# A change to a kernel

A Trainium2 kernel in raw Bass. Each change is traced through the code before it is run; then its result is given, and at the end why.

## The inputs

From the reference program:

~~~python
D_MODEL = 1024
BATCH = 1
SEQ = 512
DEPTH = 1
DEC_BATCH = 8
DEC_SEQ = 4
PAST_LEN = 1024
PAGE_SIZE = 128
HEAD_DIM = 64
FOX_HEADS = 8
DSW_HEADS = 8
FOX_W = FOX_HEADS * HEAD_DIM
DSW_W = DSW_HEADS * HEAD_DIM
DSW_WINDOWS = (128, 512, 2048)
DSW_DILATIONS = (1, 4, 16)
DSW_TAPS = DSW_WINDOWS[0] // DSW_DILATIONS[0] + 1
DSW_MAX_WINDOW = max(DSW_WINDOWS)
FFN_HIDDEN = ((8 * D_MODEL + 3 * 256 - 1) // (3 * 256)) * 256
Q_BLOCK = 128
ROPE_THETA = 10000.0
RMS_EPS = 1e-6
SCALE = HEAD_DIM ** -0.5
FORGET_BIAS_BASE = 2.0
IN_SIZES = (FOX_W, FOX_W, FOX_W, FOX_HEADS, DSW_W, DSW_W, DSW_W, D_MODEL, D_MODEL)
IN_COLS = sum(IN_SIZES)
kernel_name = "fox_dilated_window_hybrid_step"
_drawn_inputs = setup_inputs
def setup_inputs(seed: int = 0) -> dict:
    key = jax.random.key(seed)
    ks = iter(jax.random.split(key, 32))
    f32 = jnp.float32
    def nrm(shape, scale=1.0):
        return scale * jax.random.normal(next(ks), shape, f32)
    n_pages = PAST_LEN // PAGE_SIZE
    n_phys = (5 * DEC_BATCH * n_pages + 3) // 4
    win = min(DSW_MAX_WINDOW, PAST_LEN)
    inp = {}
    inp["x_prompt"] = nrm((BATCH, SEQ, D_MODEL))
    inp["x_sample"] = nrm((DEC_BATCH, DEC_SEQ, D_MODEL))
    inp["cache_k_fox"] = nrm((DEPTH, n_phys, PAGE_SIZE, FOX_HEADS, HEAD_DIM))
    inp["cache_v_fox"] = nrm((DEPTH, n_phys, PAGE_SIZE, FOX_HEADS, HEAD_DIM))
    inp["cache_logf_fox"] = jax.nn.log_sigmoid(
        FORGET_BIAS_BASE + 2.0 * jax.random.uniform(next(ks), (DEPTH, n_phys, PAGE_SIZE, FOX_HEADS), f32)
        + nrm((DEPTH, n_phys, PAGE_SIZE, FOX_HEADS), 0.5))
    inp["state_k_dsw"] = nrm((DEPTH, DEC_BATCH, win, DSW_HEADS, HEAD_DIM))
    inp["state_v_dsw"] = nrm((DEPTH, DEC_BATCH, win, DSW_HEADS, HEAD_DIM))
    inp["page_table"] = jax.random.permutation(next(ks), n_phys)[:DEC_BATCH * n_pages].reshape(
        DEC_BATCH, n_pages).astype(jnp.int32)
    inp["norm1_g"] = 1.0 + nrm((DEPTH, D_MODEL), 0.02)
    inp["w_in"] = nrm((DEPTH, D_MODEL, IN_COLS), D_MODEL ** -0.5)
    inp["b_f"] = FORGET_BIAS_BASE + 2.0 * jax.random.uniform(next(ks), (DEPTH, FOX_HEADS), f32)
    inp["q_norm_fox"] = 1.0 + nrm((DEPTH, HEAD_DIM), 0.02)
    inp["k_norm_fox"] = 1.0 + nrm((DEPTH, HEAD_DIM), 0.02)
    inp["q_norm_dsw"] = 1.0 + nrm((DEPTH, HEAD_DIM), 0.02)
    inp["k_norm_dsw"] = 1.0 + nrm((DEPTH, HEAD_DIM), 0.02)
    inp["w_o_fox"] = nrm((DEPTH, FOX_W, D_MODEL), FOX_W ** -0.5)
    inp["w_o_dsw"] = nrm((DEPTH, DSW_W, D_MODEL), DSW_W ** -0.5)
    inp["w_out"] = nrm((DEPTH, D_MODEL, D_MODEL), D_MODEL ** -0.5)
    inp["norm2_g"] = 1.0 + nrm((DEPTH, D_MODEL), 0.02)
    inp["w_gate"] = nrm((DEPTH, D_MODEL, FFN_HIDDEN), D_MODEL ** -0.5)
    inp["w_up"] = nrm((DEPTH, D_MODEL, FFN_HIDDEN), D_MODEL ** -0.5)
    inp["w_down"] = nrm((DEPTH, FFN_HIDDEN, D_MODEL), FFN_HIDDEN ** -0.5)
    return inp
def setup_inputs(seed=0):
    import zlib
    import numpy as np
    out = dict(_drawn_inputs(seed))
    spreads = {}
    factors = {'cache_logf_fox': 3.939,
     'norm1_g': 2.825,
     'q_norm_fox': 8.0,
     'k_norm_fox': 2.821,
     'q_norm_dsw': 8.0,
     'k_norm_dsw': 3.01,
     'norm2_g': 3.91}
    for name, (base, spread) in spreads.items():
        noise = np.random.default_rng([zlib.crc32(name.encode()), seed]).standard_normal(out[name].shape)
        drawn = base * np.exp(spread * noise) if base else spread * noise
        out[name] = __import__('jax').numpy.asarray(drawn.astype(out[name].dtype))
    for name, factor in factors.items():
        out[name] = (out[name] * factor).astype(out[name].dtype)
    return out
~~~

## The kernel

This version passes the check below. Parts that the changes do not touch are left out, as marked.

~~~python
import concourse.bass as bass
from concourse import mybir
from contextlib import ExitStack
D, TP, DB, DS = 1024, 512, 8, 4
TS = DB * DS
T = TP + TS
HALF = T // 2
KT = D // 128
HD, H = 64, 8
W = H * HD
NPAIR = W // 128
FFN, KF = 2816, 22
# ... lines 13 to 16 left out
PT_ = [128, 128, 128, 128, TS]
FOX, DSW = 0, 1
NCH = [NPG + 1, 6]
NALL = NCH[0] + NCH[1]
NKF = 3
KD = KF // 2
PASSES = ((0, 0), (0, 1), (1, 0))
COL_F, COL_G = 3 * W, 3 * W + H + 3 * W
BLOCKS = [W, 0, 3 * W + H + W, 3 * W + H, 2 * W, 3 * W + H + 2 * W]
C_ID, C_MEAN, C_ONE, C_TRI, C_NTRI, C_LC, C_COS, C_SIN, C_DM, C_FM = 0, 128, 256, 384, 512, 1408, 1920, 2240, 2560, 2584
C_END = 2588
def program(nc, x_prompt, x_sample, cache_k, cache_v, cache_lf, state_k, state_v, page_table, norm1_g, w_in, b_f,
# ... lines 29 to 34 left out
    with ctx:
        ctx.enter_context(nc.allow_non_contiguous_dma(reason="small parameter vectors"))
        names = set()
        def sem(name):
            return ctx.enter_context(nc.semaphore(name))
# ... lines 40 to 48 left out
        def put(shape, at=None, part=128):
            n = 1
            for s in shape:
                n *= s
            if at is None:
                at = cur[0]
                cur[0] += n + -n % 8
            assert at + n <= ARENA, (at, n)
            count[0] += 1
            return shaped(nc.alloc_sbuf_tensor_at(f"buffer{count[0]}", [part, n], f32, offset=arena_at + 4 * at)[:, :], shape)
        def put_r(name, shape, at):
            n = 1
            for s in shape:
                n *= s
            assert at + n <= ARENA, (at, n)
            t = nc.alloc_sbuf_tensor_at(name, [128, n], mybir.dt.float32r, offset=arena_at + 4 * at)
            return shaped(t[:, :], shape)
        cp = put([C_END + 4])
        ident = cp[:, C_ID:C_ID + 128]
        mean1 = cp[:, C_MEAN:C_MEAN + 128]
        ones = cp[:, C_ONE:C_ONE + 128]
        tri = cp[:, C_TRI:C_TRI + 128]
        ntri = cp[:, C_NTRI:C_NTRI + 896]
        logc = cp[:, C_LC:C_LC + 512]
        cosr = cp[:, C_COS:C_COS + 320].rearrange("p (t d) -> p t d", d=64)
        sinr = cp[:, C_SIN:C_SIN + 320].rearrange("p (t d) -> p t d", d=64)
        dmask = cp[:, C_DM:C_DM + 24].rearrange("p (c q) -> p c q", q=4)
        fmask = cp[:, C_FM:C_FM + 4]
        SEL = cur[0]
        sel = put([H, 128], part=8)
        onr = put([W], SEL)
        WDr = put([2, KD, 128], C_TRI)
        epsc = put([1])
        gains = put([4, HD])
        g1 = put([KT])
        g2 = put([KT])
# ... lines 85 to 90 stand in the diff
        lfa = put([5, H])
        negcT = put([TP], part=8)
        Qs = put([2, DB, NPAIR, 2, DS])
        mx = put([4, 1])
        mx2 = put([4, 1])
        negm = put([4, 1])
        rs = put([4, 1])
# ... lines 98 to 105 stand in the diff
        rows = put([4, 5, W], Z + 12288)
# ... lines 107 to 123 stand in the diff
        Vf = put([NCH[0], W], Z + 16896)
        Vd = put([NCH[1], W], Z + 21504)
        Kr = put([5, W], Z + 24576)
        Kx = put([4, W], Z + 2048)
        lfp = put([NCH[0], H], Z + 27136)
        cneg = put([NCH[0], H], Z + 27208)
        mp = put([128], Z + 27280)
        mcol = put([1], Z + 27408)
# ... lines 132 to 139 stand in the diff
        std2 = put([T], Z + 32256)
        tmpM = put([2, T], Z + 32800)
        Hhl = put_r("h_split", [2, KF, T], Z + 8192)
        sg = put([2, T], Z + 32128)
        tmpH = put([T], Z + 33216)
        WSD = put_r("wd_split", [2, 2, KD * 128], Z)
        yT = put([2, T], X2at)
        yst = put([2, 5, 128], X2at + 1088)
        bank = [ctx.enter_context(nc.psum_tensor(f"bank{i}", [128, 512], f32)) for i in range(8)]
# ... lines 149 to 154 left out
        xp_v = x_prompt[0].rearrange("(t p) n -> p t n", p=128)
        xs_v = x_sample.rearrange("b s n -> (b s) n")
        win_v = w_in[0].rearrange("(k p) n -> p k n", p=128)
# ... lines 158 to 163 left out
        lfs_v = lf_s[0]
        wof_v = [w[0].rearrange("(k p) n -> p k n", p=128) for w in (w_o_fox, w_o_dsw)]
        wx_v = w_out[0].rearrange("(k p) n -> p k n", p=128)
        wg_v = [w[0].rearrange("(k p) n -> p k n", p=128) for w in (w_gate, w_up)]
        wd_v = w_down[0].rearrange("(k p) n -> p k n", p=128)
# ... lines 169 to 183 stand in the diff
        st_k = sem("rows_stored")
        st_lf = sem("logf_stored")
        sts = sem("sample_rows_stored")
        cT_ps, cT_sb, cb_ps, cb_sb, nd_ok = sem("cT_in_psum"), sem("cT_ready"), sem("c_in_psum"), sem("negc_ready"), sem("ndiag_ready")
        Qs_ok = sem("Qs_ready")
        s_ps, s_mx, s_nm, p_ok, pt_ps, pt_a, pt_v, o_ps, r_ok, a_ok, at_ps, at_ok = [sem("pa_" + s) for s in (
            "scores", "max_step", "negmax", "probs", "probsT_psum", "probsT_act", "probsT_dve", "out_psum", "recip",
            "out_rows", "outT_psum", "outT_ready")]
        vf_in, l_in, vd_in = [sem(s) for s in ("vfox_in", "lfox_in", "vdsw_in")]
        k_in = [sem(f"keys_in{s}") for s in range(NKF + NCH[1])]
        w_in_ = [sem(f"w_in{s}") for s in range(4)]
        wh_ok, wl_ok, prod_ps, g_ok = sem("w_hi"), sem("w_lo"), sem("product_halves"), sem("gate_copied")
        cc_ps, cc_ok = sem("sc_in_psum"), sem("sc_ready")
        kt_ps, kt_a, kt_v, ktq = sem("skT_psum"), sem("skT_act"), sem("skT_dve"), sem("skT_used")
        sc_ps, s1_ok, mp_ok, mt_ps, m_col, dg_ok, mb_ps, sub_ok, sp_ok, sum_ok, so_ps, ri_ok, on_ok, ot_ps, sat_ok = [sem("sa_" + n) for n in (
            "scores", "biased", "chunk_max", "max_T", "max", "max_diag", "max_bc", "shifted", "probs", "sums", "outputs", "recip", "rows", "rows_T", "outT")]
        cpy = sem("state_copied")
        sg_ok, tg_ok, mt_ok, mh_ok, m_ok = sem("gates_sigmoid"), sem("merge_step"), sem("m_whole"), sem("m_hi"), sem("m_ready")
        h_ok = sem("h_ready")
        sil_ok, gm_ok, ht_ok, hh_ok, hid_ok = sem("ffn_sigmoid"), sem("ffn_gate_mul"), sem("hidden_whole"), sem("hidden_hi"), sem("hidden_ready")
        wd_in = [sem(f"wd_in{s}") for s in range(2)]
# ... lines 205 to 225 stand in the diff
            for n in range(12):
                blk, kh = n // 2, n % 2
# ... lines 228 to 233 stand in the diff
            sp.wait_ge(at_ok, 32)
            sp.wait_ge(z_init, 9)
            ring = lambda s: WR[:, s].rearrange("p (k n) -> p k n", n=128)
            def pages(b, first):
                page = [sp.value_load(ptab[0:1, ds(b * NPG + n, 1)], min_val=0, max_val=n_phys - 1) for n in range(NPG)]
                if not first:
                    sp.wait_ge(cc_ps, b)
# ... lines 241 to 245 left out
                sp.dma_start(ring(0), win_v[:, :, ds(COL_G + b * 256, 128)]).then_inc(w_in_[0], 32)
                def keys(ch, src, rows=128):
                    sp.dma_start(key_rows(ch)[0:rows], src).then_inc(k_in[key_slot(ch)], 16)
                for ch in range(NCH[0]):
                    if not (first and ch < NKF):
                        sp.wait_ge(kt_ps, b * NALL + (ch - NKF + 1 if ch >= NKF else ch - 8))
# ... lines 252 to 255 left out
                for n in range(4):
                    if not first:
                        sp.wait_ge(kt_ps, b * NALL - NCH[1] + n + 1)
                    keys(NCH[0] + n, sk_v[ds(b, 1), 512 + 128 * n:640 + 128 * n].rearrange("a g n -> (a g) n"))
                if not first:
                    sp.wait_ge(kt_ps, b * NALL)
# ... lines 262 to 265 left out
                sp.dma_start(ring(1), win_v[:, :, ds(COL_G + b * 256 + 128, 128)]).then_inc(w_in_[1], 32)
# ... lines 267 to 280 left out
            for m in range(8):
                if m < 2:
                    sp.wait_ge(wl_ok, 16 + m - 1)
                elif m < 4:
                    sp.wait_ge(kt_ps, DB * NALL)
# ... lines 286 to 296 left out
            sp.wait_ge(sat_ok, 4 * DB)
            for b in range(5, DB):
                shift(b)
            for n in range(16):
                m, kh = n // 2, n % 2
                if n >= 2:
                    sp.wait_ge(dl_ok, n - 1)
                sp.dma_start(WDr[:, kh], wd_v[:, KD * kh:KD * kh + KD, m * 128:(m + 1) * 128]).then_inc(wd_in[kh], 16)
            sp.wait_ge(cpy, 16 * 2 * DB)
            sp.wait_ge(st_k, 16 * 4)
            sp.wait_ge(st_lf, 16)
            sp.wait_ge(sts, 16 * 5)
        @block.gpsimd
        def _(pool):
            nc.gpsimd.memset(epsc, EPS).then_inc(eps_ok, 1)
# ... lines 312 to 317 stand in the diff
            for blk, out_p, out_s in ((0, kfp_v, kfs_v), (2, kdp_v, kds_v)):
                pool.wait_ge(row_ok, 5 * blk + 5)
                pool.dma_start(out_p, rows[:, blk, 0:4, :]).then_inc(st_k, 16)
                if blk == 0:
                    pool.dma_start(out_s.rearrange("b s n -> (b s) n"), rows[0:TS, blk, 4, :]).then_inc(sts, 16)
                else:
                    pool.dma_start(out_s[:, PAST - DS:PAST, :], rows[0:TS, blk, 4, :]).then_inc(sts, 16)
            for k, out_p, out_s in ((0, vfp_v, vfs_v), (1, vdp_v, vds_v)):
                pool.wait_ge(z_used, 5 * (4 + k) + 5)
                pool.dma_start(out_p, vrows[:, 0:4, k * W:(k + 1) * W]).then_inc(st_k, 16)
                if k == 0:
                    pool.dma_start(out_s.rearrange("b s n -> (b s) n"), vrows[0:TS, 4, k * W:(k + 1) * W]).then_inc(sts, 16)
                else:
                    pool.dma_start(out_s[:, PAST - DS:PAST, :], vrows[0:TS, 4, k * W:(k + 1) * W]).then_inc(sts, 16)
# ... lines 332 to 334 left out
            for k in range(2):
                for j in range(2):
                    nc.gpsimd.tensor_copy(Qs[64 * j:64 * j + 64, k, :, :, j, :],
                                          qkT[64 * j:64 * j + 64, 8 + 4 * k:12 + 4 * k, TP:T].rearrange("p c (b q) -> p b c q", q=DS)).then_inc(Qs_ok, 1)
            pool.wait_ge(Qs_ok, 4)
            for h in range(H):
                pool.wait_ge(cb_sb, h + 1)
                nc.gpsimd.tensor_tensor(ndiag[:, h], negc[:, h].rearrange("p (c n) -> p c n", n=128),
                                        tri.rearrange("p (a n) -> p a n", a=1).to_broadcast([128, 4, 128]), ALU.add).then_inc(nd_ok, 1)
            pool.wait_ge(at_ok, 32)
            nc.gpsimd.memset(mp, 0.0).then_inc(z_init, 1)
            nc.gpsimd.memset(onr, 0.0).then_inc(z_init, 1)
            for t in (Vf, lfp):
# ... lines 348 to 361 stand in the diff
                    nc.scalar.activation(dst[:, hf * HALF:(hf + 1) * HALF], bank[6 + hf][:, 0:HALF], ACT.Sqrt, bias=epsc).then_inc(ok, 1)
            def hi(dst, src, whole, n, done):
                act.wait_ge(whole, n)
                nc.scalar.copy(dst, src).then_inc(done, 1)
            def wq_hi(n):
                act.wait_ge(wq_in[n % 2], 16 * (n // 2) + 16)
# ... lines 368 to 392 stand in the diff
                    nc.scalar.activation(sq[0:P, t % 2, 0:W], rows[0:P, blk, t, :], ACT.Square).then_inc(zs_ok, 1)
                wq_hi(2 * blk + 3)
                act.wait_ge(zs_sum, 5 * blk + 5)
                nc.scalar.activation(ssum[:, blk], ssum[:, blk], ACT.Sqrt, bias=epsc, scale=1.0 / HD).then_inc(zs_std, 1)
# ... lines 397 to 409 stand in the diff
            nc.scalar.copy(negcT[0:8], bank[6][0:8, :]).then_inc(cT_sb, 1)
            for u in range(0, 16, 2):
                blk, c = u // 4, u % 4
                dst = qkT[:, 8 * (blk % 2) + 4 * (blk // 2) + c]
                sc = 1.0 if blk % 2 == 0 else HD ** -0.5
                act.wait_ge(tr_ps, u + 1)
                b0 = 2 * (u % 3)
                nc.scalar.activation(dst[:, 0:TP], bank[b0][:, :], ACT.Copy, scale=sc)
                nc.scalar.activation(dst[:, TP:T], bank[b0 + 1][:, 0:TS], ACT.Copy, scale=sc).then_inc(tr_a, 1)
            act.wait_ge(st_k, 16 * 4)
            act.wait_ge(sts, 16 * 5)
            for h in range(H):
                act.wait_ge(cb_ps, h + 1)
                nc.scalar.copy(negc[:, h], bank[6 + h % 2][:, :]).then_inc(cb_sb, 1)
            def outT(p, i):
                n = 4 * p + i
                act.wait_ge(at_ps, n + 1)
                nc.scalar.copy(AT[:, p // 4, p % 4, i * 128:(i + 1) * 128],
                               bank[6 + i % 2][:, 0:128]).then_inc(at_ok, 1)
            def step(p, u, first=False, last=False):
                if not last:
# ... lines 431 to 433 left out
                    nc.scalar.activation(PP[:, u % 2, 0:N], PP[:, u % 2, 0:N], ACT.Exp, bias=negm[:, u % 4],
                                         accum_out=rs[:, u % 4]).then_inc(p_ok, 1)
                if (u - 1) % 2 == 0 and not (first and u < 1):
                    N = 128 * ((u - 1) // 2 + 1)
                    act.wait_ge(pt_ps, 8 * p + u)
                    nc.scalar.copy(PTs[:, 0, 0:N], bank[2][:, 0:N]).then_inc(pt_a, 1)
# ... lines 440 to 447 left out
            def w_hi(c, s, first=False, gates=False):
# ... lines 449 to 454 left out
                nc.scalar.copy(WS[:, s % 2, 0], WR[:, s]).then_inc(wh_ok, 1)
            def gate(b, s, hf):
                act.wait_ge(prod_ps, 4 * b + 2 * s + hf + 1)
                act.wait_ge(c_in, 16)
                nc.scalar.copy(zg[:, ds(2 * b + s, 1), hf * HALF:(hf + 1) * HALF].rearrange("p a n -> p (a n)"),
                               bank[6 + hf][:, 0:HALF]).then_inc(g_ok, 1)
            act.wait_ge(z_init, 9)
            def keysT(b, ch):
                act.wait_ge(kt_ps, b * NALL + ch + 1)
                nc.scalar.copy(KTs[:, ch % 3], bank[TB[ch % 3]][:, :]).then_inc(kt_a, 1)
            def batch(b, first=False, last=False):
# ... lines 466 to 474 left out
                nc.scalar.activation(S1, S1, ACT.Exp).then_inc(sp_ok, 1)
# ... lines 476 to 483 left out
            for ch in range(0, NALL, 2):
                keysT(0, ch)
            batch(0, first=True)
            with act.Fori(1, DB - 1) as b:
                batch(b)
            batch(DB - 1, last=True)
            w_hi(17, 1)
# ... lines 491 to 498 stand in the diff
                hi(X2[:, 0, m], tmpM[:, m % 2], mt_ok, m + 1, mh_ok)
            for c in range(26, 34):
                w_hi(c, c % 4)
            for m in range(8):
# ... lines 503 to 505 left out
                nc.scalar.activation(sq2[:, m % 2], xT[:, m], ACT.Square).then_inc(sq2_ok, 1)
            stds(sq2_used, std2_ok, std2)
            for k in range(KT):
                hi(X2[:, 0, k], tmpM[:, k % 2], ut_ok, k + 1, uh_ok)
            def d_hi(n):
# ... lines 511 to 516 left out
                nc.scalar.copy(WSD[:, s, 0], WDr[:, s].rearrange("p k n -> p (k n)")).then_inc(dh_ok, 1)
            def silu(m, s, last=False):
# ... lines 519 to 525 left out
                act.wait_ge(c_in, 16)
                nc.scalar.copy(Hhl[:, 0, ds(m, 1)].rearrange("p a n -> p (a n)"), tmpH).then_inc(hh_ok, 1)
# ... lines 528 to 536 left out
            def yrows(m, s, warm):
# ... lines 538 to 540 left out
                nc.scalar.copy(yst[:, s, 0:4, :], bank[4 + 2 * s][:, :].rearrange("p (t n) -> p t n", n=128))
                nc.scalar.copy(yst[0:TS, s, 4, :], bank[5 + 2 * s][0:TS, 0:128]).then_inc(yst_ok, 1)
                act.wait_ge(yst_ok, m + 1)
                act.dma_start(yp_v[:, :, ds(m * 128, 128)], yst[:, s, 0:4, :]).then_inc(y_st[s], 16)
                act.dma_start(ys_v[:, ds(m * 128, 128)], yst[0:TS, s, 4, :]).then_inc(y_st[s], 16)
# ... lines 546 to 549 left out
                if m >= 1:
                    yrows(m - 1, (m - 1) % 2, m >= 3)
            yrows(7, 1, True)
            for s in range(2):
                act.wait_ge(y_st[s], 32 * 4)
# ... lines 555 to 564 stand in the diff
            def scaled(std, rok, ok, g, src, sdt, tmp, whole_ok, hi_ok):
                dve.wait_ge(std, 2)
                V.reciprocal(sdt, sdt).then_inc(rok, 1)
                dve.wait_ge(rok, 1)
                for k in range(KT + 1):
                    if k < KT:
                        if k >= 2:
                            dve.wait_ge(ok, k - 1)
# ... lines 573 to 597 stand in the diff
                    P = PT_[t]
                    dve.wait_ge(zs_ok, 5 * blk + t + 1)
                    V.reduce_sum(ssum[0:P, blk, t, :], sq[0:P, t % 2, 0:W].rearrange("p (h d) -> p h d", d=HD), AX.X).then_inc(zs_sum, 1)
                wq_lo(2 * blk + 3)
                dve.wait_ge(zs_std, blk + 1)
                V.reciprocal(ssum[:, blk], ssum[:, blk]).then_inc(zs_inv, 1)
                dve.wait_ge(zs_inv, blk + 1)
                n = i0
                for t in range(5):
                    P = PT_[t]
                    r = rows[0:P, blk, t, :].rearrange("p (h d) -> p h d", d=HD)
                    inv = ssum[0:P, blk, t, :].rearrange("p (h e) -> p h e", e=1)
                    g = gains[0:P, blk:blk + 1, :]
                    V.tensor_tensor(r, r, inv.to_broadcast([P, H, HD]), ALU.mult).then_inc(row_s, 1)
                    n = n + 1
                    dve.wait_ge(row_s, n)
                    if not rope:
                        V.tensor_tensor(r, r, g.to_broadcast([P, H, HD]), ALU.mult).then_inc(row_ok, 1)
                        continue
                    V.tensor_tensor(r, r, g.to_broadcast([P, H, HD]), ALU.mult).then_inc(row_s, 1)
                    n = n + 1
                    dve.wait_ge(row_s, n)
                    a, bb = [rt[0:P, e].rearrange("p (h d) -> p h d", d=HD) for e in range(2)]
                    V.tensor_tensor(a, r, cosr[0:P, t:t + 1, :].to_broadcast([P, H, HD]), ALU.mult).then_inc(row_s, 1)
                    for e in range(2):
                        V.tensor_tensor(bb[:, :, 32 * e:32 * e + 32], r[:, :, 32 - 32 * e:64 - 32 * e],
                                        sinr[0:P, t:t + 1, 32 * e:32 * e + 32].to_broadcast([P, H, 32]), ALU.mult).then_inc(row_s, 1)
                    n = n + 3
                    dve.wait_ge(row_s, n)
                    V.tensor_tensor(r, a, bb, ALU.add).then_inc(row_ok, 1)
                return n
# ... lines 629 to 634 stand in the diff
                blk, c = u // 4, u % 4
                dst = qkT[:, 8 * (blk % 2) + 4 * (blk // 2) + c]
                sc = 1.0 if blk % 2 == 0 else HD ** -0.5
                dve.wait_ge(tr_ps, u + 1)
                b0 = 2 * (u % 3)
                V.tensor_scalar(dst[:, 0:TP], bank[b0][:, :], sc, None, ALU.mult)
                V.tensor_scalar(dst[:, TP:T], bank[b0 + 1][:, 0:TS], sc, None, ALU.mult).then_inc(tr_v, 1)
            dve.wait_ge(nd_ok, H)
            dve.wait_ge(cb_sb, H)
            def step(p, u, kind, first=False, last=False):
                if not last:
# ... lines 646 to 652 left out
                    if kind == FOX:
                        h = 2 * p + j
                        V.tensor_tensor_reduce(PP[:, u % 2, i * 128:N], bank[u % 2][:, i * 128:N],
                                               ndiag[:, h, i, :],
                                               1.0, NEG, ALU.add, ALU.max, mx[:, e]).then_inc(s_mx, 1)
                        mxs = mxs + 1
                        last_mx = mx
                        if i > 0:
                            dve.wait_ge(s_mx, mxs)
                            V.tensor_tensor_reduce(PP[:, u % 2, 0:i * 128], bank[u % 2][:, 0:i * 128],
                                                   negc[:, h, 0:i * 128],
                                                   1.0, mx[:, e], ALU.add, ALU.max, mx2[:, e]).then_inc(s_mx, 1)
                            mxs = mxs + 1
                            last_mx = mx2
                    else:
                        V.tensor_tensor_reduce(PP[:, u % 2, 0:N], bank[u % 2][:, 0:N], logc[:, (3 - i) * 128:512],
                                               1.0, NEG, ALU.add, ALU.max, mx[:, e]).then_inc(s_mx, 1)
# ... lines 670 to 672 left out
                    V.tensor_scalar(negm[:, e], last_mx[:, e], -1.0, None, ALU.mult).then_inc(s_nm, 1)
# ... lines 674 to 678 left out
                if not (first and u < 2):
                    v = (u - 2) % 8
                    n = 8 * p + u - 2
                    V.reciprocal(rinv[:, v % 4], rs[:, v % 4]).then_inc(r_ok, 1)
# ... lines 683 to 686 left out
                    V.tensor_scalar(Arow[:, (v // 2) % 2, 64 * (v % 2):64 * (v % 2) + 64], bank[4 + v % 2][:, 0:HD], rinv[:, v % 4], None, ALU.mult).then_inc(a_ok, 1)
# ... lines 688 to 693 left out
            part = [slice(0, NCH[0]), slice(NCH[0], NALL)]
            def own(k, j):
                at = 32 * k + DS * j
                return bank[4][64 * j:64 * j + 64, :].rearrange("p (c x) -> p c x", x=128)[:, :, at:at + DS]
            def w_lo(c, s):
                dve.wait_ge(wh_ok, c + 1)
                V.tensor_tensor(WS[:, s % 2, 1], WR[:, s], WS[:, s % 2, 0].bitcast(f32), ALU.subtract).then_inc(wl_ok, 1)
# ... lines 701 to 761 left out
            for m in range(8):
# ... lines 763 to 767 left out
                for k in range(2):
                    for hf in range(2):
                        c = slice(hf * HALF, (hf + 1) * HALF)
                        V.tensor_tensor(tg[:, k, c], zg[:, m + 8 * k, c], bank[b0 + 2 * k + hf][:, 0:HALF], ALU.mult).then_inc(tg_ok, 1)
                w_lo(18 + m, (18 + m) % 4)
                dve.wait_ge(tg_ok, 4 * m + 4)
                V.tensor_tensor(tmpM[:, m % 2], tg[:, 0], tg[:, 1], ALU.add).then_inc(mt_ok, 1)
# ... lines 775 to 786 left out
            dve.wait_ge(h_ok, KT)
            scaled(std2_ok, rstd2_ok, u_ok, g2, xT, std2, tmpM, ut_ok, uh_ok)
            def hidden(m, s, last=False):
                b0, c0 = 4 * s, 32 + 2 * m
                dve.wait_ge(sil_ok, 2 * m + 2)
                for hf in range(2):
                    c = slice(hf * HALF, (hf + 1) * HALF)
                    V.tensor_tensor(sg[:, s, c], sg[:, s, c], bank[b0 + hf][:, 0:HALF], ALU.mult).then_inc(gm_ok, 1)
# ... lines 795 to 803 left out
                V.tensor_tensor(Hhl[:, 1, ds(m, 1)].rearrange("p a n -> p (a n)"), tmpH,
                                Hhl[:, 0, ds(m, 1)].rearrange("p a n -> p (a n)").bitcast(f32), ALU.subtract).then_inc(hid_ok, 1)
# ... lines 806 to 816 left out
            for m in range(8):
# ... lines 818 to 823 left out
                for hf in range(2):
                    c = slice(hf * HALF, (hf + 1) * HALF)
                    i = V.tensor_tensor(yT[:, m % 2, c], xT[:, m, c], bank[2 * (m % 2) + hf][:, 0:HALF], ALU.add)
                i.then_inc(y_ok, 1)
        @block.tensor
        def _(pe):
            mm = nc.tensor.matmul
            def halves(banks, w, src, ks, done, first=True, last=True):
                for hf in range(2):
                    for n, (a, b) in enumerate(PASSES):
                        for e, k in enumerate(ks):
                            x = mm(banks[hf][:, 0:HALF], w(a, e), src[:, b, k, hf * HALF:(hf + 1) * HALF],
                                   start=(first and n == 0 and e == 0), stop=(last and n == 2 and e == len(ks) - 1))
# ... lines 837 to 878 stand in the diff
                i = mm(bank[6][0:8, :], lfx[:, j, :], ntri[:, 384 - 128 * j:896 - 128 * j], start=(j == 0), stop=(j == 3))
            i.then_inc(cT_ps, 1)
            for u in range(16):
                blk, c = u // 4, u % 4
                b0 = 2 * (u % 3)
                if c == 0:
                    pe.wait_ge(row_ok, 5 * blk + 5)
                if u == 0:
                    pe.wait_ge(z_used, 30)
                if u >= 3:
                    pe.wait_ge(tr_v if u % 2 == 0 else tr_a, (u - 3) // 2 + 1)
                for t in range(4):
                    nc.tensor.transpose(bank[b0][:, t * 128:(t + 1) * 128], rows[:, blk, t, c * 128:(c + 1) * 128], ident)
                nc.tensor.transpose(bank[b0 + 1][:, 0:TS], rows[0:TS, blk, 4, c * 128:(c + 1) * 128], ident[0:TS, 0:TS]).then_inc(tr_ps, 1)
            pe.wait_ge(cT_sb, 1)
            for h in range(H):
                if h >= 2:
                    pe.wait_ge(cb_sb, h - 1)
                mm(bank[6 + h % 2][:, :], sel[0:8, h, :], negcT[0:8], start=True, stop=True).then_inc(cb_ps, 1)
# ... lines 898 to 932 left out
            def block_out(p, i, first=False):
# ... lines 934 to 936 left out
                nc.tensor.transpose(bank[6 + i % 2][:, 0:128], Arow[:, i % 2, :], ident).then_inc(at_ps, 1)
# ... lines 938 to 1141 left out
def kernel(**inputs):
# ... lines 1143 to 1147 left out
    cpack, selin = constants()
# ... lines 1149 to 1160 left out
~~~

## The check

Each version is built for the chip and then run in the instruction-level simulator with its race detector on. The run must end, and the outputs must be finite and agree with the reference within bounds. A version can fail by a data race, a semaphore race, a deadlock, NaN or inf, wrong values, a read of memory that it has not written, or a refusal by the build. The simulator fills memory that was never written with NaN and refuses most reads of bytes that still belong to an earlier tile. The race detector takes semaphore waits and drains, with what follows from them, as order. Queue order serves between TensorE's matmuls and transposes, except in the row-tile case below; on another engine it does not order a compute instruction's write after an earlier compute instruction's read, whatever the distance. It also counts as data races, when nothing orders them, two engines on one PSUM bank and 32-partition quadrant, reads included; two matmuls from different row tiles of one tiling mode into one bank and quadrant; and two Pool instructions in which different Q7 cores both read or both write the same 16 partitions, the cores being counted from each operand's start partition. A wait on an engine's compute instruction covers its earlier compute instructions. Most reads of SBUF or PSUM bytes last written under another tensor's name are refused, padding included.

## Change 1, to the kernel above

~~~diff
--- before.py
+++ after.py
@@ -85,6 +85,8 @@
         bf = put([H])
         ptab = put([64]).bitcast(i32)
         rstd = put([T])
+        ssq = put([5])
+        rst = put([5])
         ssum = put([4, 5, H])
         lfx = put([5, H])
         lfe = put([5, H])
@@ -98,8 +100,9 @@
         rinv = put([4, 1])
         xT = put([KT, T])
         X2at = cur[0]
-        put([2, KT, T])
-        X2 = put_r("x_split", [2, KT, T], X2at)
+        put([2 * KT * T + 96])
+        X2f = put_r("x_split", [2 * KT * T + 96], X2at)
+        X2 = X2f[:, 0:2 * KT * T].rearrange("p (a k n) -> p a k n", a=2, k=KT)
         Z = cur[0]
         WQ = put([2, 4, W], Z)
         WQs = put_r("wqkv_split", [2, 2, 4, W], Z + 4096)
@@ -107,17 +110,19 @@
         xrow = put([5, D], Z + 12288)
         vrows = put([5, 2 * W], Z + 22528)
         sq = put([2, T], Z + 27648)
+        sqx = put([D], Z + 27648)
         rt = put([2, W], Z + 28736)
         wf = put([KT, H], Z + 29760)
-        wfs = put_r("wf_split", [2, KT, H], Z + 29824)
-        tmpA = put([2, T], Z + 29952)
+        xgs = put([KT, TS], Z + 29824)
+        dgx = put([5, 128], Z + 30080)
+        fT = put([640], Z + 30720, part=8)
         qkT = put([16, T], Z)
         negc = put([H, TP], Z + 12288)
         ndiag = put([H, 4, 128], Z + 16384)
         PP = put([2, TP], Z + 20480)
         PTs = put([2, TP], Z + 21504)
-        Arow = put([2, 128], Z + 27648)
-        AT = put([2, NPAIR, T], Z + 27904)
+        Arow = put([2, 128], Z + 32144)
+        AT = put([2, NPAIR, T], Z + 27792)
         WR = put([4, 1024], Z)
         WS = put_r("w_split", [2, 2, 1024], Z + 4096)
         zg = put([16, T], Z + 8192)
@@ -132,8 +137,8 @@
         dg = put([64], Z + 27416)
         ps_ = put([64], Z + 27480)
         ri = put([1], Z + 27544)
-        KTs = put([3, W], Z + 32256)
-        S1 = put([NALL, 32], Z + 33792)
+        KTs = put([3, W], Z + 32144)
+        S1 = put([NALL, 32], Z + 33680)
         Ahl = put_r("a_split", [2, 2 * NPAIR, T], Z + 16896)
         tg = put([2, T], Z + 25600)
         sq2 = put([2, T], Z + 26688)
@@ -169,15 +174,17 @@
         yp_v = y_p[0].rearrange("(t p) n -> p t n", p=128)
         ys_v = y_s.rearrange("b s n -> (b s) n")
         n_phys = ck_v.shape[0]
-        c_in, x_in, f_in = sem("consts_in"), sem("x_in"), sem("wf_in")
-        xT_ps, xT_sb = sem("xT_in_psum"), sem("xT_ready")
-        sq_ok, sq_used, std_ok, rstd_ok, xn_ok = [sem("n1_" + s) for s in ("squared", "summed", "std", "rstd", "xn_ready")]
+        c_in, id_in, g_in, f_in = sem("consts_in"), sem("ident_in"), sem("norm1_g_in"), sem("wf_in")
+        x_in = [sem(f"x_in{t}") for t in range(5)]
+        xT_ps, xT_sb, xs_ps, xs_ok, xsh_ok = sem("xT_in_psum"), sem("xT_ready"), sem("xsT_in_psum"), sem("xsT_scaled"), sem("xs_hi")
+        ss_ok, std_ok, rst_ok, dgx_ok, rb_ps, rb_ok, xn_ok = [sem("n1_" + s) for s in ("summed", "std", "rstd", "rstd_diag", "rstd_bc_psum", "rstd_bc", "xn_ready")]
+        fT_ps, fT_ok, wfg_ok, pad_ok, zn_ok = sem("fT_in_psum"), sem("fT_copied"), sem("wf_scaled"), sem("pads_zeroed"), sem("gate_normed")
         sq2_ok, sq2_used, std2_ok, rstd2_ok, u_ok = [sem("n2_" + s) for s in ("squared", "summed", "std", "rstd", "u_ready")]
         z_init, eps_ok = sem("zeroed"), sem("eps_laid")
         f_ps, lfx_ok, lfe_ok, lf_ok = sem("f_in_psum"), sem("f_biased"), sem("f_act"), sem("logf_ready")
         wq_in = [sem(f"wqkv_in{s}") for s in range(2)]
-        wqh_ok, wql_ok, wfh_ok, wfl_ok = sem("wqkv_hi"), sem("wqkv_lo"), sem("wf_hi"), sem("wf_lo")
-        xt_ok, xh_ok, ut_ok, uh_ok, ah_ok, al_ok = [sem(n) for n in ("xn_whole", "xn_hi", "u_whole", "u_hi", "a_hi", "a_lo")]
+        wqh_ok, wql_ok = sem("wqkv_hi"), sem("wqkv_lo")
+        xh_ok, ut_ok, uh_ok, ah_ok, al_ok = [sem(n) for n in ("xn_hi", "u_whole", "u_hi", "a_hi", "a_lo")]
         z_ps, z_used = sem("z_in_psum"), sem("z_copied")
         zs_ok, zs_sum, zs_std, zs_inv, row_s, row_ok = [sem("row_" + s) for s in ("squared", "summed", "std", "inverse", "step", "done")]
         tr_ps, tr_a, tr_v = sem("qkT_in_psum"), sem("qkT_copied_act"), sem("qkT_copied_dve")
@@ -205,21 +212,14 @@
         dh_ok, dl_ok = sem("wd_hi"), sem("wd_lo")
         d_ps, y_ok, yt_ps, yst_ok = sem("down_out"), sem("yT_ready"), sem("y_in_psum"), sem("y_rows_ready")
         y_st = [sem(f"y_stored{s}") for s in range(2)]
-        N_CONST = 10
+        N_CONST = 9
         block = ctx.enter_context(nc.Block())
         @block.sync
         def _(sp):
-            sp.dma_start(cp[:, 0:C_END], cpack).then_inc(c_in, 16)
-            sp.dma_start(xrow[:, 0:4, :], xp_v).then_inc(x_in, 16)
-            sp.dma_start(xrow[0:TS, 4, :], xs_v).then_inc(x_in, 16)
-            sp.dma_start(sel[0:8], selin.rearrange("h (a c) -> h a c", c=128)).then_inc(c_in, 16)
-            sp.dma_start(g1, norm1_g[0].rearrange("(k p) -> p k", p=128)).then_inc(c_in, 16)
-            sp.dma_start(g2, norm2_g[0].rearrange("(k p) -> p k", p=128)).then_inc(c_in, 16)
-            for n, g in enumerate((kn_f, qn_f, kn_d, qn_d)):
-                sp.dma_start(gains[:, n, :], g[0:1, :].to_broadcast([128, HD])).then_inc(c_in, 16)
-            sp.dma_start(bf, b_f[0:1, :].to_broadcast([128, H])).then_inc(c_in, 16)
-            sp.dma_start(ptab[0:1, :], page_table.rearrange("b n -> (b n)").rearrange("(a n) -> a n", a=1)).then_inc(c_in, 16)
-            sp.dma_start(wf, win_v[:, :, COL_F:COL_F + H]).then_inc(f_in, 16)
+            sp.dma_start(ident, cpack[:, C_ID:C_ID + 128]).then_inc(id_in, 16)
+            sp.dma_start(xrow[0:TS, 4, :], xs_v).then_inc(x_in[4], 16)
+            for t in range(4):
+                sp.dma_start(xrow[:, t, :], xp_v[:, t, :]).then_inc(x_in[t], 16)
             def shift(b):
                 sp.dma_start(kds_v[b, 0:PAST - DS], sk_v[b, DS:PAST]).then_inc(cpy, 16)
                 sp.dma_start(vds_v[b, 0:PAST - DS], sv_v[b, DS:PAST]).then_inc(cpy, 16)
@@ -228,6 +228,9 @@
                 if n >= 2:
                     sp.wait_ge(wql_ok, n - 1)
                 sp.dma_start(WQ[:, n % 2], win_v[:, 4 * kh:4 * kh + 4, BLOCKS[blk]:BLOCKS[blk] + W]).then_inc(wq_in[n % 2], 16)
+                if n == 1:
+                    sp.dma_start(cp[:, C_MEAN:C_END], cpack[:, C_MEAN:C_END]).then_inc(c_in, 16)
+                    sp.dma_start(wf, win_v[:, :, COL_F:COL_F + H]).then_inc(f_in, 16)
                 if n % 2 and n >= 3:
                     shift(blk - 1)
             sp.wait_ge(sts, 16 * 5)
@@ -312,6 +315,15 @@
             nc.gpsimd.memset(Qs, 0.0).then_inc(z_init, 1)
             nc.gpsimd.memset(lfx, 0.0).then_inc(z_init, 1)
             nc.gpsimd.memset(ssum, 1.0).then_inc(z_init, 1)
+            nc.gpsimd.memset(ssq, 1.0).then_inc(pad_ok, 1)
+            nc.gpsimd.memset(X2f[:, 2 * KT * T:], 0.0).then_inc(pad_ok, 1)
+            nc.gpsimd.memset(fT[0:8], 0.0).then_inc(pad_ok, 1)
+            pool.dma_start(sel[0:8], selin.rearrange("h (a c) -> h a c", c=128)).then_inc(c_in, 16)
+            for n, g in enumerate((kn_f, qn_f, kn_d, qn_d)):
+                pool.dma_start(gains[:, n, :], g[0:1, :].to_broadcast([128, HD])).then_inc(c_in, 16)
+            pool.dma_start(bf, b_f[0:1, :].to_broadcast([128, H])).then_inc(c_in, 16)
+            pool.dma_start(ptab[0:1, :], page_table.rearrange("b n -> (b n)").rearrange("(a n) -> a n", a=1)).then_inc(c_in, 16)
+            pool.dma_start(g2, norm2_g[0].rearrange("(k p) -> p k", p=128)).then_inc(c_in, 16)
             pool.wait_ge(lf_ok, 3)
             pool.dma_start(lf_p[0, 0].rearrange("(t p) h -> p t h", p=128), lfx[:, 0:4, :]).then_inc(st_lf, 16)
             pool.dma_start(lfs_v.rearrange("b s h -> (b s) h"), lfx[0:TS, 4, :]).then_inc(sts, 16)
@@ -348,14 +360,12 @@
                 nc.gpsimd.memset(t[:, NPG, :], 0.0).then_inc(z_init, 1)
             nc.gpsimd.memset(Vd[:, 5, :], 0.0).then_inc(z_init, 1)
             nc.gpsimd.memset(key_rows(NALL - 1), 0.0).then_inc(z_init, 1)
+            pool.wait_ge(rb_ok, 2)
+            for n in range(16):
+                pool.wait_ge(g_ok, 2 * n + 2)
+                nc.gpsimd.tensor_tensor(zg[:, n, :], zg[:, n, :], rstd, ALU.mult).then_inc(zn_ok, 1)
         @block.scalar
         def _(act):
-            def squares(ok, used, inn, src, dst):
-                for k in range(KT):
-                    act.wait_ge(inn, k + 1)
-                    if k >= 2:
-                        act.wait_ge(used, k - 1)
-                    nc.scalar.activation(dst[:, k % 2], src[:, k], ACT.Square).then_inc(ok, 1)
             def stds(used, ok, dst):
                 act.wait_ge(used, KT)
                 for hf in range(2):
@@ -368,25 +378,48 @@
                 if n >= 2:
                     act.wait_ge(z_ps, 5 * (n - 1))
                 nc.scalar.copy(WQs[:, n % 2, 0], WQ[:, n % 2]).then_inc(wqh_ok, 1)
-            act.wait_ge(c_in, 16 * N_CONST)
+            act.dma_start(g1, norm1_g[0].rearrange("(k p) -> p k", p=128)).then_inc(g_in, 16)
+            act.wait_ge(pad_ok, 1)
+            for n, t in enumerate((4, 0, 1, 2, 3)):
+                P = PT_[t]
+                act.wait_ge(x_in[t], 16)
+                if n:
+                    act.wait_ge(ss_ok, n)
+                nc.scalar.activation(sqx[0:P], xrow[0:P, t, :], ACT.Square, accum_out=ssq[0:P, t:t + 1]).then_inc(ss_ok, 1)
             act.wait_ge(eps_ok, 1)
-            squares(sq_ok, sq_used, xT_sb, xT, sq)
-            stds(sq_used, std_ok, rstd)
-            hi(wfs[:, 0], wf, f_in, 16, wfh_ok)
+            act.wait_ge(ss_ok, 5)
+            nc.scalar.activation(ssq, ssq, ACT.Sqrt, bias=epsc, scale=1.0 / D).then_inc(std_ok, 1)
+            act.wait_ge(g_in, 16)
+            act.wait_ge(xs_ok, 1)
+            nc.scalar.copy(X2[:, 0, :, TP:T], xgs).then_inc(xsh_ok, 1)
             for k in range(KT):
-                hi(X2[:, 0, k], tmpA[:, k % 2], xt_ok, k + 1, xh_ok)
-            wq_hi(0)
+                act.wait_ge(xT_ps, k + 1)
+                nc.scalar.activation(X2[:, 0, k, 0:TP], bank[k][:, :], ACT.Copy, scale=g1[:, k:k + 1]).then_inc(xh_ok, 1)
+                if k == 4:
+                    wq_hi(0)
+            for k in range(KT):
+                nc.scalar.copy(xT[:, k, 0:TP], bank[k][:, :]).then_inc(xT_sb, 1)
             wq_hi(1)
-            act.wait_ge(lfx_ok, 3)
-            nc.scalar.activation(lfe, lfe, ACT.Exp, scale=-1.0).then_inc(lfe_ok, 1)
-            act.wait_ge(lfe_ok, 1)
-            nc.scalar.activation(lfe, lfe, ACT.Ln, bias=1.0).then_inc(lfe_ok, 1)
+            act.wait_ge(rst_ok, 1)
+            def rstd_rows():
+                act.wait_ge(rb_ps, 1)
+                nc.scalar.copy(rstd[:, 0:TP], bank[6][:, :]).then_inc(rb_ok, 1)
+                nc.scalar.copy(rstd[:, TP:T], bank[7][:, 0:TS]).then_inc(rb_ok, 1)
+                act.wait_ge(fT_ps, 1)
+                act.wait_ge(pad_ok, 3)
+                nc.scalar.copy(fT[0:8, 0:TP], bank[5][0:8, :]).then_inc(fT_ok, 1)
+                nc.scalar.copy(fT[0:8, TP:T], bank[7][0:8, TS:2 * TS]).then_inc(fT_ok, 1)
+            def forget_exp():
+                act.wait_ge(lfx_ok, 6)
+                nc.scalar.activation(lfe, lfe, ACT.Exp, scale=-1.0).then_inc(lfe_ok, 1)
+                act.wait_ge(lfe_ok, 1)
+                nc.scalar.activation(lfe, lfe, ACT.Ln, bias=1.0).then_inc(lfe_ok, 1)
             def rows_block(blk):
                 wq_hi(2 * blk + 2)
                 for t in range(5):
                     P = PT_[t]
                     act.wait_ge(z_ps, 10 * blk + 5 + t + 1)
-                    nc.scalar.copy(rows[0:P, blk, t, :], bank[t][128 - P:128, :]).then_inc(z_used, 1)
+                    nc.scalar.activation(rows[0:P, blk, t, :], bank[t][0:P, :], ACT.Copy, scale=rst[0:P, t:t + 1]).then_inc(z_used, 1)
                     act.wait_ge(z_used, 5 * blk + t + 1)
                     if 5 * blk + t >= 2:
                         act.wait_ge(zs_sum, 5 * blk + t - 1)
@@ -397,13 +430,17 @@
             act.wait_ge(z_init, 3)
             for blk in range(4):
                 rows_block(blk)
+                if blk == 0:
+                    rstd_rows()
+                if blk == 2:
+                    forget_exp()
             for k in range(2):
                 if k == 0:
                     wq_hi(10)
                 for t in range(5):
                     P = PT_[t]
                     act.wait_ge(z_ps, 10 * (4 + k) + 5 + t + 1)
-                    nc.scalar.copy(vrows[0:P, t, k * W:(k + 1) * W], bank[t][128 - P:128, :]).then_inc(z_used, 1)
+                    nc.scalar.activation(vrows[0:P, t, k * W:(k + 1) * W], bank[t][0:P, :], ACT.Copy, scale=rst[0:P, t:t + 1]).then_inc(z_used, 1)
                 if k == 0:
                     wq_hi(11)
             act.wait_ge(cT_ps, 1)
@@ -491,8 +528,7 @@
             for k in range(2 * NPAIR):
                 hi(Ahl[:, 0, k], AT[:, k // NPAIR, k % NPAIR], sat_ok, 4 * DB, ah_ok)
             for m in range(8):
-                if m == 0:
-                    act.wait_ge(g_ok, 4 * DB)
+                act.wait_ge(zn_ok, m + 9)
                 nc.scalar.activation(zg[:, m:m + 9:8, :], zg[:, m:m + 9:8, :], ACT.Sigmoid).then_inc(sg_ok, 1)
             for m in range(8):
                 w_hi(18 + m, (18 + m) % 4)
@@ -555,10 +591,6 @@
         @block.vector
         def _(dve):
             V = nc.vector
-            for k in range(KT):
-                dve.wait_ge(xT_ps, k + 1)
-                V.tensor_copy(xT[:, k, 0:TP], bank[2 * (k % 2)][:, :])
-                V.tensor_copy(xT[:, k, TP:T], bank[2 * (k % 2) + 1][:, 0:TS]).then_inc(xT_sb, 1)
             def lo(dst, whole, part, done_hi, n, done):
                 dve.wait_ge(done_hi, n)
                 V.tensor_tensor(dst, whole, part.bitcast(f32), ALU.subtract).then_inc(done, 1)
@@ -573,25 +605,40 @@
                         V.scalar_tensor_tensor(tmp[:, k % 2], src[:, k], g[:, k:k + 1], sdt, ALU.mult, ALU.mult).then_inc(whole_ok, 1)
                     if k >= 1:
                         lo(X2[:, 1, k - 1], tmp[:, (k - 1) % 2], X2[:, 0, k - 1], hi_ok, k, ok)
-            dve.wait_ge(xT_sb, KT)
-            dve.wait_ge(c_in, 16 * N_CONST)
-            lo(wfs[:, 1], wf, wfs[:, 0], wfh_ok, 1, wfl_ok)
-            scaled(std_ok, rstd_ok, xn_ok, g1, xT, rstd, tmpA, xt_ok, xh_ok)
+            dve.wait_ge(g_in, 16)
+            dve.wait_ge(xs_ps, 1)
+            xs_rows = bank[7][:, 0:KT * TS].rearrange("p (k n) -> p k n", n=TS)
+            V.tensor_tensor(xgs, xs_rows, g1.rearrange("p (k e) -> p k e", e=1).to_broadcast([128, KT, TS]), ALU.mult).then_inc(xs_ok, 1)
+            V.tensor_copy(xT[:, :, TP:T], xs_rows).then_inc(xs_ok, 1)
+            dve.wait_ge(xs_ok, 1)
+            lo(X2[:, 1, :, TP:T], xgs, X2[:, 0, :, TP:T], xsh_ok, 1, xn_ok)
+            for k in range(KT):
+                dve.wait_ge(xh_ok, k + 1)
+                V.scalar_tensor_tensor(X2[:, 1, k, 0:TP], bank[k][:, :], g1[:, k:k + 1], X2[:, 0, k, 0:TP].bitcast(f32), ALU.mult, ALU.subtract).then_inc(xn_ok, 1)
             wq_lo = lambda n: lo(WQs[:, n % 2, 1], WQ[:, n % 2], WQs[:, n % 2, 0], wqh_ok, n + 1, wql_ok)
             wq_lo(0)
+            dve.wait_ge(std_ok, 1)
+            V.reciprocal(rst, ssq).then_inc(rst_ok, 1)
+            dve.wait_ge(rst_ok, 1)
+            for t in range(5):
+                V.tensor_scalar(dgx[:, t, :], ident, rst[:, t:t + 1], None, ALU.mult).then_inc(dgx_ok, 1)
             wq_lo(1)
-            dve.wait_ge(f_ps, 1)
+            dve.wait_ge(f_in, 16)
+            V.tensor_tensor(wf, wf, g1.rearrange("p (k e) -> p k e", e=1).to_broadcast([128, KT, H]), ALU.mult).then_inc(wfg_ok, 1)
+            def forget_bias():
+                dve.wait_ge(f_ps, 1)
+                for t in range(5):
+                    P = PT_[t]
+                    V.scalar_tensor_tensor(lfx[0:P, t, :], bank[5][0:P, t * H:(t + 1) * H], rst[0:P, t:t + 1], bf[0:P], ALU.mult, ALU.add).then_inc(lfx_ok, 1)
+                dve.wait_ge(lfx_ok, 5)
+                V.scalar_tensor_tensor(lfe, lfx, -1.0, lfx, ALU.mult, ALU.max).then_inc(lfx_ok, 1)
+                V.tensor_scalar(lfa, lfx, 0.0, None, ALU.min).then_inc(lf_ok, 1)
+            def forget_log():
+                dve.wait_ge(lf_ok, 1)
+                dve.wait_ge(lfe_ok, 2)
+                V.tensor_tensor(lfx, lfa, lfe, ALU.subtract).then_inc(lf_ok, 2)
+            dve.wait_ge(c_in, 16 * N_CONST)
             dve.wait_ge(z_init, 3)
-            fp = bank[5][:, 0:40].rearrange("p (t h) -> p t h", h=H)
-            bfb = bf.rearrange("p (a h) -> p a h", a=1)
-            V.tensor_tensor(lfx[:, 0:4], fp[:, 0:4], bfb.to_broadcast([128, 4, H]), ALU.add).then_inc(lfx_ok, 1)
-            V.tensor_tensor(lfx[0:TS, 4], fp[96:128, 4], bf[96:128], ALU.add).then_inc(lfx_ok, 1)
-            dve.wait_ge(lfx_ok, 2)
-            V.scalar_tensor_tensor(lfe, lfx, -1.0, lfx, ALU.mult, ALU.max).then_inc(lfx_ok, 1)
-            V.tensor_scalar(lfa, lfx, 0.0, None, ALU.min).then_inc(lf_ok, 1)
-            dve.wait_ge(lf_ok, 1)
-            dve.wait_ge(lfe_ok, 2)
-            V.tensor_tensor(lfx, lfa, lfe, ALU.subtract).then_inc(lf_ok, 2)
             def norm_block(blk, rope, i0):
                 wq_lo(2 * blk + 2)
                 for t in range(5):
@@ -629,6 +676,10 @@
             n = 0
             for blk in range(4):
                 n = norm_block(blk, blk >= 2, n)
+                if blk == 1:
+                    forget_bias()
+                if blk == 2:
+                    forget_log()
             wq_lo(10)
             wq_lo(11)
             for u in range(1, 16, 2):
@@ -837,42 +888,62 @@
                     if done is not None:
                         x.then_inc(done, 1)
                 return x
-            pe.wait_ge(c_in, 16 * N_CONST)
-            pe.wait_ge(x_in, 32)
+            pe.wait_ge(id_in, 16)
+            pe.wait_ge(x_in[4], 16)
             for k in range(KT):
-                if k >= 2:
-                    pe.wait_ge(xT_sb, k - 1)
-                for t in range(4):
-                    nc.tensor.transpose(bank[2 * (k % 2)][:, t * 128:(t + 1) * 128], xrow[:, t, k * 128:(k + 1) * 128], ident)
-                nc.tensor.transpose(bank[2 * (k % 2) + 1][:, 0:TS], xrow[0:TS, 4, k * 128:(k + 1) * 128], ident[0:TS, 0:TS]).then_inc(xT_ps, 1)
+                i = nc.tensor.transpose(bank[7][:, k * TS:(k + 1) * TS], xrow[0:TS, 4, k * 128:(k + 1) * 128], ident[0:TS, 0:TS])
+            i.then_inc(xs_ps, 1)
+            for t in range(4):
+                pe.wait_ge(x_in[t], 16)
+                for k in range(KT):
+                    if t == 0 and k == 7:
+                        pe.wait_ge(xs_ok, 2)
+                    i = nc.tensor.transpose(bank[k][:, t * 128:(t + 1) * 128], xrow[:, t, k * 128:(k + 1) * 128], ident)
+                    if t == 3:
+                        i.then_inc(xT_ps, 1)
             def mean_square(ok, used, src):
                 for k in range(KT):
                     pe.wait_ge(ok, k + 1)
                     for hf in range(2):
                         i = mm(bank[6 + hf][:, 0:HALF], mean1, src[:, k % 2, hf * HALF:(hf + 1) * HALF], start=(k == 0), stop=(k == KT - 1))
                     i.then_inc(used, 1)
-            mean_square(sq_ok, sq_used, sq)
-            tile = [slice(t * 128, t * 128 + 128) for t in range(4)] + [slice(T - 128, T)]
-            pe.wait_ge(xn_ok, KT)
-            pe.wait_ge(wfl_ok, 1)
-            for t in range(5):
-                for n, (a, b) in enumerate(PASSES):
-                    for k in range(KT):
-                        i = mm(bank[5][:, 8 * t:8 * t + 8], X2[:, a, k, tile[t]], wfs[:, b, k, :], start=(n == 0 and k == 0), stop=(n == 2 and k == KT - 1))
-            i.then_inc(f_ps, 1)
+            def x_tile(a, k, t):
+                at = (a * KT + k) * T + t * 128
+                return X2f[:, at:at + 128]
             def qkv(blk, first):
                 for kh in range(2):
                     pe.wait_ge(wql_ok, 2 * blk + kh + 1)
                     for t in range(5):
                         if not first and kh == 0:
                             pe.wait_ge(z_used, 5 * blk + t - 4)
+                        if first and kh == 0:
+                            pe.wait_ge(xT_sb, t + 1)
+                            pe.wait_ge(xn_ok, 5 if t < 4 else KT + 1)
                         for n, (a, b) in enumerate(PASSES):
                             for k in range(4):
-                                x = mm(bank[t][:, :], X2[:, a, 4 * kh + k, tile[t]], WQs[:, kh, b, k, :],
+                                x = mm(bank[t][:, :], x_tile(a, 4 * kh + k, t), WQs[:, kh, b, k, :],
                                        start=(kh == 0 and n == 0 and k == 0), stop=(kh == 1 and n == 2 and k == 3))
                         x.then_inc(z_ps, 1)
+            pe.wait_ge(pad_ok, 2)
             qkv(0, True)
-            with pe.Fori(1, 6) as blk:
+            pe.wait_ge(xT_sb, KT)
+            pe.wait_ge(c_in, 16 * N_CONST)
+            pe.wait_ge(dgx_ok, 5)
+            for t in range(4):
+                mm(bank[6][:, t * 128:(t + 1) * 128], ones, dgx[:, t, :], start=True, stop=True)
+            mm(bank[7][:, 0:TS], ones[0:TS], dgx[0:TS, 4, 0:TS], start=True, stop=True).then_inc(rb_ps, 1)
+            pe.wait_ge(wfg_ok, 1)
+            for k in range(KT):
+                mm(bank[5][0:8, :], wf[:, k, :], xT[:, k, 0:TP], start=(k == 0), stop=(k == KT - 1))
+            for k in range(KT):
+                i = mm(bank[7][0:8, TS:2 * TS], wf[:, k, :], xT[:, k, TP:T], start=(k == 0), stop=(k == KT - 1))
+            i.then_inc(fT_ps, 1)
+            qkv(1, False)
+            pe.wait_ge(fT_ok, 2)
+            for t in range(5):
+                i = nc.tensor.transpose(bank[5][:, t * H:(t + 1) * H], fT[0:8, t * 128:(t + 1) * 128], ident[0:8, 0:8])
+            i.then_inc(f_ps, 1)
+            with pe.Fori(2, 6) as blk:
                 qkv(blk, False)
             pe.wait_ge(lf_ok, 3)
             for j in range(4):
~~~

### Trace

1. Hunks in order.
- Arena: adds `ssq`, `rst`; `X2f` with 96 pad columns; `sqx`, `xgs`, `dgx`, `fT`; moves `Arow`, `AT`, `KTs`, `S1`.
- Semaphores: `x_in` becomes five; adds `id_in`, `g_in`, `xs_*`, `rst_ok`, `dgx_ok`, `rb_*`, `fT_*`, `pad_ok`, `zn_ok`; `N_CONST` 9.
- Sync: identity and x rows load first; the rest of `cp` and `wf` follow weight block 1.
- Pool: pads and small parameter loads; at the end `zg` times `rstd`.
- ACT: row squares; X2 high part from `bank[k]`; a second loop copies `xT` from `bank[k]`; rows scaled by `rst`; `rstd_rows`, `forget_exp`.
- DVE: sample rows from bank 7; X2 low part from `bank[k]`; reciprocal, diagonals, `wf` scaling, `forget_bias`, `forget_log`.
- PE: transposes into banks 0-7; `x_tile`; broadcast of rstd in banks 6 and 7; forget product in banks 5 and 7.

2. Constants count. Increments of `c_in`: the `cp` remainder 1 on sync; on Pool `sel` 1, gains 4, `bf` 1, `ptab` 1, `g2` 1. The sum is 9, so 144 equals `16 * N_CONST`. `g1` has its own `g_in`, waited by ACT before its scale and by DVE first thing.

3. Padding. `x_tile(a, k, 4)` starts at column 512 of a 544-column row and reads 96 columns into the next row. For a=1, k=7 the read ends at 2*8*544+96, exactly the pad, zeroed under the name `x_split` and covered by `pad_ok` 2. For k=3 it reads the k=4 row, which `xn_ok` at KT+1 = 9 covers for t=4. For t<4 and kh=0, `xn_ok` 5 covers the sample part and k=0..3. By kh=1 the value 9 has been awaited. Is the result rows 32-127 harmful? Only `bank[t][0:P]` is read, so no.

4. Bank 7 at the start. PE writes sample transposes to bank 7 and raises `xs_ps`; DVE reads twice, `xs_ok` 2. PE's first prompt write to bank 7 is at t=0, k=7, behind `pe.wait_ge(xs_ok, 2)`. That is ordered.

5. Prompt transposes and their readers. At t=3 each `bank[k]` transpose raises `xT_ps`. ACT's first loop waits `xT_ps` k+1, reads `bank[k]` and raises `xh_ok`. DVE waits `xh_ok` k+1, then reads the same bank:
`V.scalar_tensor_tensor(X2[:, 1, k, 0:TP], bank[k][:, :], ...)`. ACT's first read therefore precedes DVE's.

6. ACT then runs a second loop with no wait in it: `nc.scalar.copy(xT[:, k, 0:TP], bank[k][:, :]).then_inc(xT_sb, 1)`. Does anything place it after DVE's read of `bank[k]`, whose completion is `xn_ok` k+2?
- Trip k=0: ACT has waited `xT_ps` 8 and, inside the first loop, `wq_in[0]` through `wq_hi(0)`. It has waited `xs_ok` 1, which DVE raises before its loop. No wait on `xn_ok` stands here.
- Trip k=4: likewise, nothing.
- Trip k=7: DVE can read bank 7 only after `xh_ok` 8, which ACT raises immediately before the second loop.
The reverse order is missing too: DVE waits `xh_ok` only, never `xT_sb`.

7. Thus ACT and DVE both read all 128 partitions of `bank[k]` unordered. The Trainium skill's PSUM page says every pairing of two different engines on one bank and quadrant raises the collision, ScalarE-read with VectorE-read included. The check counts reads too. For k=7, DVE's read follows `xh_ok` 8 while ACT starts over at bank 0; even where times do not overlap, no semaphore separates them. For these banks the PE waits in `qkv` (`xT_sb`, `xn_ok`) only protect the later overwrites. The suspicion stands.

8. A second place is bank 7 after the first product. PE writes `bank[7][:, 0:TS]` and raises `rb_ps`, waits `wfg_ok` (DVE), and writes `bank[7][0:8, TS:2 * TS]`. ACT in `rstd_rows` waits `rb_ps` 1 and copies `rstd[:, TP:T]` from `bank[7][:, 0:TS]`; its `fT_ps` wait comes only after that. Columns differ, but bank 7 and quadrant 0 are shared. Earlier ACT waits inside `rows_block(0)` reach `z_ps` 10 at most, from before the forget matmuls. So PE's write and ACT's read are also unordered, although timing may well separate them.

9. Bank 5. PE's product there is read by ACT before `fT_ok`; PE waits `fT_ok` 2 before transposing into bank 5, and DVE reads after `f_ps`. Ordered.

10. Deadlock. `qkv(1)` needs weight blocks 2 and 3, split inside block 0's row work, which needs nothing from PE after `qkv(0)`. `rstd_rows` needs `fT_ps`, issued before `qkv(1)`. `f_ps` needs `fT_ok`, after `qkv(1)`. `forget_bias` comes after block 1 on DVE and `forget_exp` after block 2 on ACT, `forget_log` last: `lfx_ok` reaches 5+1 = 6 and `lf_ok` 1+2 = 3. No cycle appears in the printed lines.

11. Operand legality. `rst` is a per-partition fp32 scale; `dgx` and `ones` are fp32; the Pool product takes `zg` and `rstd`, both in SBUF. `fT` columns 544-639 come from the memset under the same name. `ssq` rows above 31 of column 4 come from the memset of 1.0, behind `pad_ok` 1. Nothing is refused here. Moved buffers `AT`, `KTs` and `S1` have some accesses in lines left out, and no verdict is drawn from them.

12. Weighing. The arithmetic appears consistent, with rstd factored out of both the rows and the forget gate. The first fault met is the unordered ACT and DVE reading of `bank[k]` in the input stage; the bank 7 pair of step 8 follows. Both lack an ordering semaphore on every schedule, so the race detector should report a PSUM bank conflict before values are compared.

Verdict before the run: it fails with a data race (chance of passing: 6 in 100).

### Result

The version was refused by the build.

~~~text
AssertionError: memset: ap has dtype dt.float32r, which MEMSET cannot write (the compiler back end fails NEFF generation with NCC_IXCG864, an ISA check); memset a float32 bitcast of the access pattern instead, ap.bitcast(dt.float32), which fills it with the constant's float32 bits (a float32r matmul truncates the low 12 mantissa bits of whatever the tile holds)
  line 1229, in kernel: program(nc, *args)
  line 312, in program: @block.gpsimd
  line 319, in _: nc.gpsimd.memset(X2f[:, 2 * KT * T:], 0.0).then_inc(pad_ok, 1)
~~~

## Trying a fix

The message refuses a memset at line 319: its access pattern has dtype float32r, which MEMSET cannot write. `X2f` comes from `put_r`, which allocates float32r, and the added line `nc.gpsimd.memset(X2f[:, 2 * KT * T:], 0.0)` clears its 96 pad columns under that dtype. Step 3 checked the pad's extent and name but not its dtype. A repair can write the same zeros as float32 under the same tensor; a bitcast of that slice does so. The other printed memsets fill float32 buffers. The refusal came before any run, so the two unordered PSUM accesses of steps 6 and 8 are still there: ACT's second reading of `bank[k]` needs DVE's `xn_ok` at `k + 2`, and ACT's bank 7 copy needs `fT_ps` first.

~~~diff
--- before.py
+++ after.py
@@ -317,5 +317,5 @@
             nc.gpsimd.memset(ssum, 1.0).then_inc(z_init, 1)
             nc.gpsimd.memset(ssq, 1.0).then_inc(pad_ok, 1)
-            nc.gpsimd.memset(X2f[:, 2 * KT * T:], 0.0).then_inc(pad_ok, 1)
+            nc.gpsimd.memset(X2f[:, 2 * KT * T:].bitcast(f32), 0.0).then_inc(pad_ok, 1)
             nc.gpsimd.memset(fT[0:8], 0.0).then_inc(pad_ok, 1)
             pool.dma_start(sel[0:8], selin.rearrange("h (a c) -> h a c", c=128)).then_inc(c_in, 16)
@@ -399,4 +399,5 @@
                     wq_hi(0)
             for k in range(KT):
+                act.wait_ge(xn_ok, k + 2)
                 nc.scalar.copy(xT[:, k, 0:TP], bank[k][:, :]).then_inc(xT_sb, 1)
             wq_hi(1)
@@ -405,6 +406,6 @@
                 act.wait_ge(rb_ps, 1)
                 nc.scalar.copy(rstd[:, 0:TP], bank[6][:, :]).then_inc(rb_ok, 1)
+                act.wait_ge(fT_ps, 1)
                 nc.scalar.copy(rstd[:, TP:T], bank[7][:, 0:TS]).then_inc(rb_ok, 1)
-                act.wait_ge(fT_ps, 1)
                 act.wait_ge(pad_ok, 3)
                 nc.scalar.copy(fT[0:8, 0:TP], bank[5][0:8, :]).then_inc(fT_ok, 1)
~~~

The bitcast keeps the bytes and the name `x_split`, so the memset becomes legal and the padded reads stay covered. `xn_ok` rises once for the sample rows and once per k, so `k + 2` follows DVE's reading of `bank[k]`; DVE needs only `xh_ok`, already raised, so no cycle forms. PE reaches `fT_ps` without `rb_ok`, and its later start flag leaves the broadcast data in place. The remaining risk is a build refusal in blocks not yet built, or a hazard in left-out lines. Chance of passing: 72 in 100.

The patched version stopped with an error in the simulator.

~~~text
RuntimeError: Attempt to update semaphore #100 consts_in but it's being used by a software dma
~~~

### A second try, on top of the first

The run shows the first fault gone: the build now succeeds and the simulator starts, so the refused memset was the cause there. Whether the two PSUM repairs hold is not shown yet. Another fault it hid now appears: `consts_in`, which is `c_in`, gets an update while a software DMA uses it. Change 1 moved eight parameter loads to Pool, whose DMAs are software-generated, yet left the `cp` remainder on sync, a hardware-generated one, incrementing the same semaphore. The count of 9 in step 2 adds the two kinds together. Each kind needs its own semaphore. The `wf` load follows on the same sync queue, so `f_in` can count both up to 32, without a new semaphore. `N_CONST` becomes 8, and DVE and PE must await `f_in` 32.

~~~diff
--- before.py
+++ after.py
@@ -213,5 +213,5 @@
         d_ps, y_ok, yt_ps, yst_ok = sem("down_out"), sem("yT_ready"), sem("y_in_psum"), sem("y_rows_ready")
         y_st = [sem(f"y_stored{s}") for s in range(2)]
-        N_CONST = 9
+        N_CONST = 8
         block = ctx.enter_context(nc.Block())
         @block.sync
@@ -230,5 +230,5 @@
                 sp.dma_start(WQ[:, n % 2], win_v[:, 4 * kh:4 * kh + 4, BLOCKS[blk]:BLOCKS[blk] + W]).then_inc(wq_in[n % 2], 16)
                 if n == 1:
-                    sp.dma_start(cp[:, C_MEAN:C_END], cpack[:, C_MEAN:C_END]).then_inc(c_in, 16)
+                    sp.dma_start(cp[:, C_MEAN:C_END], cpack[:, C_MEAN:C_END]).then_inc(f_in, 16)
                     sp.dma_start(wf, win_v[:, :, COL_F:COL_F + H]).then_inc(f_in, 16)
                 if n % 2 and n >= 3:
@@ -625,5 +625,5 @@
                 V.tensor_scalar(dgx[:, t, :], ident, rst[:, t:t + 1], None, ALU.mult).then_inc(dgx_ok, 1)
             wq_lo(1)
-            dve.wait_ge(f_in, 16)
+            dve.wait_ge(f_in, 32)
             V.tensor_tensor(wf, wf, g1.rearrange("p (k e) -> p k e", e=1).to_broadcast([128, KT, H]), ALU.mult).then_inc(wfg_ok, 1)
             def forget_bias():
@@ -930,4 +930,5 @@
             pe.wait_ge(xT_sb, KT)
             pe.wait_ge(c_in, 16 * N_CONST)
+            pe.wait_ge(f_in, 32)
             pe.wait_ge(dgx_ok, 5)
             for t in range(4):
~~~

After the patch only Pool's loads raise `c_in`, 8 in all or 128, and only the two sync loads raise `f_in`, 32 in all. Both waits ask for the full total, so neither can pass early. PE awaits `f_in` before `ones` is read, and DVE before `cosr` and `logc`. Sync issues both loads without waiting on later work, so no deadlock is added. The remaining risk is a race or numerical fault that the early stop hid, perhaps in left-out lines. Chance of passing: 70 in 100.

The patched version passed the check.

The run confirms the whole patch under the check; it was not run on a chip. It cures both reported errors, and `c_in` now takes Pool's loads alone. The two PSUM waits were not tested alone. They give up overlap: ACT's `xT` copies follow DVE's reads, and its bank 7 copy follows the forget product. DVE's `wf` scaling also awaits the `cp` remainder. "The other printed memsets fill float32 buffers" is not shown for `key_rows(NALL - 1)`, whose definition is left out.

## Why change 1 failed

The deciding rule is the first message's: a memset takes its dtype from the access pattern, and slicing `X2f` keeps what `put_r` gave it. Before the change no pad existed: the last tile was `slice(T - 128, T)`, which ends inside its row, so nothing in the split buffer had to be cleared.

The second rule is the simulator's: a semaphore that a software DMA is using takes no update from a hardware one. All ten loads on `c_in` used to be issued from sync, so the kinds never met. The Trainium skill's DMA page has the two kinds: DMAs from GpSimd are software-generated, those from SP and ACT hardware-generated.

On a chip. The build refuses this version, so no program exists and nothing reaches a chip.

The trace in hindsight. Step 11 went wrong. It closed operand legality with "Nothing is refused here" and never tested the memset of `X2f`. Step 3 passed over the same line, calling the pad "zeroed under the name `x_split`" without asking whether a memset may write that dtype.

Step 2 counted the nine increments of `c_in` rightly, and named the queue of each, but did not ask whether sync and Pool may share one semaphore. The second fault stood in that list.

The races of steps 6 to 8 were reported by no run, since the first version stopped in the build and both PSUM waits were in place before anything ran. The code supports both: no printed wait orders the `bank[k]` reads or the bank 7 pair. The patched version orders them. Step 12 ranked these races first, although a build refusal precedes any run.

To carry over. When a change adds a memset, look up the dtype of the tensor behind the slice: the build refuses a memset whose access pattern is float32r, and bitcasting the access pattern to float32 cures that. When a change moves a DMA to another engine, check that its semaphore is not shared between software and hardware DMAs.
